# Reworked tail of the output projection: matmul order in the last column block, and how mean square, weighting, scaling and residual are split between engines

A Trainium2 kernel in raw Bass, reviewed for correctness before it was run.

## The reference

~~~python
import jax, jax.numpy as jnp
from jax import lax
import numpy as np
D_MODEL = 2048
BATCH = 1
SEQ = 256
DEPTH = 1
GRID_W = 64
NA_HEAD_DIM = 64
NA_WIDTH = D_MODEL // 2
NA_HEADS = NA_WIDTH // NA_HEAD_DIM
NA_WIN_ROWS = 8
NA_WIN_COLS = 16
HG_KEY_DIM = 128
HG_VAL_DIM = 128
HG_WIDTH = D_MODEL // 2
HG_HEADS = HG_WIDTH // HG_VAL_DIM
HG_KEY_WIDTH = HG_HEADS * HG_KEY_DIM
HG_CHUNK = 64
N_BRANCHES = 2
NORM_EPS = 1e-6
IN_COLS = 4 * NA_WIDTH + 3 * HG_KEY_WIDTH + 2 * HG_WIDTH + N_BRANCHES * D_MODEL
kernel_name = "hybrid_natten_hgrn2_gated_merge_encoder"
def _rmsnorm(x, w):
    xf = x.astype(jnp.float32)
    y = xf * lax.rsqrt(jnp.mean(xf * xf, axis=-1, keepdims=True) + NORM_EPS)
    return (y * w.astype(jnp.float32)).astype(x.dtype)
def _neighbourhood_attention(q, k, v, rpb):
    B, T, H, Dh = q.shape
    rows = T // GRID_W
    wr = min(NA_WIN_ROWS, rows)
    qg = q.reshape(B, rows, GRID_W, H, Dh)
    kg = k.reshape(B, rows, GRID_W, H, Dh)
    vg = v.reshape(B, rows, GRID_W, H, Dh)
    qc = jnp.arange(GRID_W)
    kc = jnp.arange(GRID_W)
    cs = jnp.clip(qc - NA_WIN_COLS // 2, 0, GRID_W - NA_WIN_COLS)
    col_mask = (kc[None, :] >= cs[:, None]) & (kc[None, :] < cs[:, None] + NA_WIN_COLS)
    col_idx = jnp.clip(kc[None, :] - qc[:, None] + NA_WIN_COLS - 1, 0, 2 * NA_WIN_COLS - 2)
    scale = Dh ** -0.5
    def row_block(r):
        rs = jnp.clip(r - wr // 2, 0, rows - wr)
        kb = lax.dynamic_slice_in_dim(kg, rs, wr, axis=1)
        vb = lax.dynamic_slice_in_dim(vg, rs, wr, axis=1)
        qr = lax.dynamic_index_in_dim(qg, r, axis=1, keepdims=False)
        s = jnp.einsum('bqhd,bjkhd->bhqjk', qr, kb).astype(jnp.float32) * scale
        row_idx = rs + jnp.arange(wr) - r + NA_WIN_ROWS - 1
        bias = rpb[:, row_idx][:, :, col_idx]
        s = s + jnp.transpose(bias, (0, 2, 1, 3)).astype(jnp.float32)[None]
        s = jnp.where(col_mask[None, None, :, None, :], s, -jnp.inf)
        p = jax.nn.softmax(s.reshape(B, H, GRID_W, wr * GRID_W), axis=-1).astype(v.dtype)
        return jnp.einsum('bhqn,bnhd->bqhd', p, vb.reshape(B, wr * GRID_W, H, Dh))
    o = lax.map(row_block, jnp.arange(rows))
    return jnp.transpose(o, (1, 0, 2, 3, 4)).reshape(B, T, H, Dh)
def _gated_linear_scan(q, k, v, log_f):
    B, T, H, Dk = q.shape
    Dv = v.shape[-1]
    C = HG_CHUNK
    N = T // C
    def to_chunks(a):
        return a.reshape(B, N, C, H, a.shape[-1]).transpose(1, 0, 3, 2, 4)
    causal = jnp.tril(jnp.ones((C, C), dtype=bool))
    def step(S, inp):
        qb, kb, vb, gb = inp
        A = jnp.cumsum(gb, axis=2)
        diff = A[:, :, :, None, :] - A[:, :, None, :, :]
        decay = jnp.exp(jnp.where(causal[:, :, None], diff, -jnp.inf))
        scores = jnp.sum(qb[:, :, :, None, :] * kb[:, :, None, :, :] * decay, axis=-1)
        o = jnp.einsum('bhts,bhsv->bhtv', scores, vb) + \
            jnp.einsum('bhtd,bhdv->bhtv', qb * jnp.exp(A), S)
        A_last = A[:, :, -1, :]
        S = jnp.exp(A_last)[..., None] * S + \
            jnp.einsum('bhsd,bhsv->bhdv', kb * jnp.exp(A_last[:, :, None, :] - A), vb)
        return S, o
    S0 = jnp.zeros((B, H, Dk, Dv), jnp.float32)
    _, o = lax.scan(step, S0, (to_chunks(q), to_chunks(k), to_chunks(v), to_chunks(log_f)))
    return o.transpose(1, 0, 3, 2, 4).reshape(B, T, H, Dv)
def _hgrn2_bidirectional(q, f_fwd, f_bwd, i, lb):
    q = q.astype(jnp.float32)
    i = i.astype(jnp.float32)
    def gates(fl, lbd):
        fl = fl.astype(jnp.float32)
        f = lbd + (1.0 - lbd) * jax.nn.sigmoid(fl)
        return jnp.log(f), (1.0 - lbd) * jax.nn.sigmoid(-fl)
    lf_f, k_f = gates(f_fwd, lb[0])
    lf_b, k_b = gates(f_bwd, lb[1])
    o_fwd = _gated_linear_scan(q, k_f, i, lf_f)
    flip = lambda a: jnp.flip(a, axis=1)
    o_bwd = flip(_gated_linear_scan(flip(q), flip(k_b), flip(i), flip(lf_b)))
    return o_fwd + o_bwd
def setup_inputs(seed: int = 0) -> dict:
    key = jax.random.key(seed)
    ks = jax.random.split(key, 11)
    f32 = jnp.float32
    nrm = lambda k, s: jax.random.normal(k, s, f32)
    x = nrm(ks[0], (BATCH, SEQ, D_MODEL))
    norm_pre_w = 1.0 + 0.02 * nrm(ks[1], (DEPTH, D_MODEL))
    w_in = nrm(ks[2], (DEPTH, D_MODEL, IN_COLS)) * D_MODEL ** -0.5
    b_gate = 0.02 * nrm(ks[3], (DEPTH, N_BRANCHES * D_MODEL))
    na_rel_bias = 0.1 * nrm(ks[4], (DEPTH, NA_HEADS, 2 * NA_WIN_ROWS - 1, 2 * NA_WIN_COLS - 1))
    hg_lb_logits = 0.5 * nrm(ks[5], (DEPTH + 1, 2, HG_KEY_WIDTH))
    hg_norm_w = 1.0 + 0.02 * nrm(ks[6], (DEPTH, HG_WIDTH))
    w_branch = nrm(ks[7], (DEPTH, NA_WIDTH + HG_WIDTH, D_MODEL)) * NA_WIDTH ** -0.5
    w_out = nrm(ks[8], (DEPTH, D_MODEL, D_MODEL)) * D_MODEL ** -0.5
    norm_post_w = 1.0 + 0.02 * nrm(ks[9], (DEPTH, D_MODEL))
    return {"x": x, "norm_pre_w": norm_pre_w, "w_in": w_in, "b_gate": b_gate,
            "na_rel_bias": na_rel_bias, "hg_lb_logits": hg_lb_logits, "hg_norm_w": hg_norm_w,
            "w_branch": w_branch, "w_out": w_out, "norm_post_w": norm_post_w}
def reference(x, norm_pre_w, w_in, b_gate, na_rel_bias, hg_lb_logits, hg_norm_w, w_branch, w_out, norm_post_w):
    B, T, _ = x.shape
    lb_all = jnp.cumsum(jax.nn.softmax(hg_lb_logits.astype(jnp.float32), axis=0), axis=0)
    splits = [int(s) for s in np.cumsum([NA_WIDTH] * 4 + [HG_KEY_WIDTH] * 3 + [HG_WIDTH] * 2)]
    for l in range(DEPTH):
        xn = _rmsnorm(x, norm_pre_w[l])
        h = xn @ w_in[l]
        na_q, na_k, na_v, na_z, hg_q, hg_ff, hg_fb, hg_i, hg_z, gate_pre = jnp.split(h, splits, axis=-1)
        ha = lambda a: a.reshape(B, T, NA_HEADS, NA_HEAD_DIM)
        o_a = _neighbourhood_attention(ha(na_q), ha(na_k), ha(na_v), na_rel_bias[l]).reshape(B, T, NA_WIDTH)
        o_a = o_a * jax.nn.silu(na_z)
        hk = lambda a: a.reshape(B, T, HG_HEADS, HG_KEY_DIM)
        lb = lb_all[l].reshape(2, HG_HEADS, HG_KEY_DIM)
        o_b = _hgrn2_bidirectional(hk(hg_q), hk(hg_ff), hk(hg_fb), hg_i.reshape(B, T, HG_HEADS, HG_VAL_DIM), lb)
        o_b = _rmsnorm(o_b, hg_norm_w[l].reshape(HG_HEADS, HG_VAL_DIM)).reshape(B, T, HG_WIDTH).astype(x.dtype)
        o_b = o_b * jax.nn.silu(hg_z)
        g = jax.nn.sigmoid(gate_pre + b_gate[l])
        g_a, g_b = jnp.split(g, N_BRANCHES, axis=-1)
        y = g_a * (o_a @ w_branch[l, :NA_WIDTH]) + g_b * (o_b @ w_branch[l, NA_WIDTH:])
        x = x + _rmsnorm(y @ w_out[l], norm_post_w[l])
    return x
_drawn_inputs = setup_inputs
def setup_inputs(seed=0):
    import zlib
    import numpy as np
    out = dict(_drawn_inputs(seed))
    spreads = {}
    factors = {'b_gate': 8.0, 'na_rel_bias': 12.269, 'hg_norm_w': 11.446, 'norm_post_w': 11.275}
    for name, (base, spread) in spreads.items():
        noise = np.random.default_rng([zlib.crc32(name.encode()), seed]).standard_normal(out[name].shape)
        drawn = base * np.exp(spread * noise) if base else spread * noise
        out[name] = __import__('jax').numpy.asarray(drawn.astype(out[name].dtype))
    for name, factor in factors.items():
        out[name] = (out[name] * factor).astype(out[name].dtype)
    return out
~~~

## The kernel before

This version passed the check below.

Parts that the change does not touch are left out, as marked.

~~~python
from contextlib import ExitStack
import concourse.bass as bass
from concourse import mybir
ALU = mybir.AluOpType
ACT = mybir.ActivationFunctionType
AX = mybir.AxisListType
F32 = mybir.dt.float32
F32R = mybir.dt.float32r
U32 = mybir.dt.uint32
P = 128
T = 256
D = 2048
KT = D // P
NG = 8
GRID_W = 64
ROWS = T // GRID_W
HEAD = 64
WIN_C = 16
HALF_W = GRID_W // 2
SQ = 32
BAND = 3 * SQ
SEEN = 5 * SQ
EPS = 1e-6
NEG = -1e30
IN_SLOTS = 10
TAIL_GATES = (24, 25, 27, 28, 29, 30, 26, 31)
I_SLOTS = (30, 31)
TAIL = len(TAIL_GATES)
PRE_BLOCKS = 4
N_PRE = 4 * PRE_BLOCKS
M_IN = NG * IN_SLOTS + TAIL
N_IN = N_PRE + M_IN
N_BR = D // P
LAST_BLOCK = 3
RAW = 4
HALVES = 4
SHARED_BLOCKS = ((0, 2), (0, 3), (1, 2))
LEVELS = 8
EARLY_LEVELS, LATE_LEVELS = (0, 1, 2), (3, 4, 5, 6)
STRIP = 32
WARM_UP = 6
KEEP_WARM = 2
FIRST_K = 4
NSLOT_Q, NSLOT_K, NSLOT_Z, NSLOT_F, NSLOT_B, NSLOT_HQ, NSLOT_G0, NSLOT_G1, NSLOT_G2, NSLOT_HZ = range(10)
COL_TILE = {NSLOT_Q: 0, NSLOT_K: 8, NSLOT_Z: 24, NSLOT_F: 40, NSLOT_B: 48, NSLOT_HQ: 32, NSLOT_HZ: 64}
V_TILE, I_TILE, GATE_TILE = 16, 56, 72
V_HOME, I_HOME = 3, 5
# ... lines 48 to 61 left out
def encoder_layer(nc, x, norm_pre_w, w_in, b_gate, band_bias, hg_lb_logits, hg_norm_w, w_branch,
# ... lines 63 to 66 left out
    with ExitStack() as ctx:
        def sb(name, shape, dt=F32):
            return ctx.enter_context(nc.sbuf_tensor(name, shape, dt))
        def sem(name):
            return ctx.enter_context(nc.semaphore(name))
# ... lines 72 to 116 left out
        psum = ctx.enter_context(nc.psum_tensor("psum", [P, 8, 512], F32))
# ... lines 118 to 176 left out
        tail_landed, block_sq, out_taken = sem("tail_landed"), sem("block_sq"), sem("out_taken")
        fin_step, msq2_ready, rstd2_ready = sem("fin_step"), sem("msq2_ready"), sem("rstd2_ready")
        out_ready, pool_out_ready, out_stored = sem("out_ready"), sem("pool_out_ready"), sem("out_stored")
        scaled = sem("scaled")
        def wait(engine, semaphore, value):
            if isinstance(value, int) and value <= 0:
                return
            engine.wait_ge(semaphore, value)
        def grid_rows(ap, t):
            return ap[0].rearrange("(r u c) d -> u c r d", r=ROWS, u=2)[t]
        def store(engine, t, c):
            engine.dma_start(grid_rows(out, t)[:, :, c * 512:(c + 1) * 512],
                             o_tok[:, t, c * 512:(c + 1) * 512]).then_inc(out_stored, 16)
        def made(g, s):
            return g * IN_SLOTS + (s + 1)
        def raw_count(n4, r):
            return n4 * 16 + (16 if r > 1 else 0)
        def place(g, s):
            n = g * IN_SLOTS + (N_PRE + s)
            return n, n % RAW, raw_count(n // RAW, n % RAW)
        def early_place(n):
            return n, n % RAW, raw_count(n // RAW, n % RAW)
        def token_tiles(home, c, t):
            first = big[:, 12 * c + home, t * P:(t + 1) * P]
            return bass.AP(first.tensor, first.offset, [list(first.ap[0]), [3 * T, 4], [1, P]])
        def by_columns(ap):
            return ap.rearrange("p (c r) -> p r c", r=ROWS)
        def by_rows(ap):
            return ap.rearrange("p (r c) -> p r c", r=ROWS)
        def turned_square(r, j):
            before, behind = r == 0 and j == 0, r == 2 and j == 3
            u0, halves = (1, 1) if before else (0, 1 if behind else 2)
            key_square = (j + r - 1) % 4
            src = prob[SQ * j:SQ * (j + 1), 0:SQ]
            src = bass.AP(src.tensor, src.offset + u0 * BAND + r * SQ,
                          [list(src.ap[0]), [2 * BAND, 2], [BAND, halves], [1, SQ]])
            kt, column = (0, 4) if before else (1, 0) if behind else (0, j)
            dst = prob_t[SQ * key_square:SQ * (key_square + 1), 0, kt, SQ * column:SQ * (column + 1)]
            dst = bass.AP(dst.tensor, dst.offset, [list(dst.ap[0]), [2 * SEEN, 2], [SEEN + SQ, halves], [1, SQ]])
            return dst, src
        def at(ap, i):
            if isinstance(i, int):
                return ap[:, i]
            return ap[:, bass.ds(i, 1)].rearrange("p a b -> p (a b)")
        def block_columns(ap, c):
            return ap[:, 512 * c:512 * (c + 1)] if isinstance(c, int) else ap[:, bass.ds(c * 512, 512)]
        def column(ap, i):
            return ap[:, i:i + 1] if isinstance(i, int) else ap[:, bass.ds(i, 1)]
        def both_tiles(ap):
            return bass.AP(ap.tensor, ap.offset, [list(ap.ap[0]), [3 * P, 2], [1, P]])
        blk = ctx.enter_context(nc.Block())
        @blk.sync
        def _(sp):
            def load(r, src, n):
                wait(sp, lo_ready, n * 2 - 2 * RAW + 2)
                dst = raw[:, r, :]
                k = src.shape[1]
                sp.dma_start(dst.rearrange("p (k c) -> p k c", k=k), src).then_inc(raw_landed[r], 16)
            def load_bias(g):
                wait(sp, s_taken, g)
                sp.dma_start(bias[:, :, :].rearrange("p a k -> p (a k)"), band_bias[g]).then_inc(bias_landed, 16)
            def time_order(g):
                if g == 0:
                    sp.wait_ge(block_taken, 2 * PRE_BLOCKS)
                wait(sp, hg_out, g - 1)
# ... lines 242 to 247 left out
            def group(g):
                for s in range(IN_SLOTS):
                    if s == 1:
                        load_bias(g)
                    if s == 4:
                        time_order(g)
                    col = g + COL_TILE[s] if s in COL_TILE else g * 3 + (GATE_TILE + s - NSLOT_G0)
                    n, r, _ = place(g, s)
                    load(r, w_in_v[:, :, col * P:col * P + P], n)
            def load_x(first_k, last_k, t, landed):
                cols = slice(first_k * P, last_k * P)
                sp.dma_start(x_tok[:, t, cols], grid_rows(x, t)[:, :, cols]).then_inc(landed, 16)
            def early(n):
                c, r = n // 4, n % 4
                col = (V_TILE if c < 2 else I_TILE) * P + (c % 2) * 512
# ... lines 263 to 302 left out
        def _(pool):
# ... lines 304 to 321 left out
            pool.wait_ge(msq_ready, 1)
            nc.gpsimd.tensor_tensor(rstd, msq, neg_half.to_broadcast([P, 2]), ALU.pow).then_inc(rstd_ready, 1)
            def set_ones(g):
                if g == 0:
                    pool.wait_ge(act_ready, KT // 2)
                wait(pool, dec_ready, g * LEVELS)
                nc.gpsimd.memset(hg[:, 2:4, :], 1.0).then_inc(ones_set, 1)
            def power(g):
                pool.wait_ge(ms_ready, g + 1)
                nc.gpsimd.tensor_tensor(hg_rst, hg_ms, neg_half.to_broadcast([P, 2]), ALU.pow).then_inc(rst_ready, 1)
            set_ones(0)
            for g in range(1, NG):
                set_ones(g)
                power(g - 1)
            power(NG - 1)
            def out_power(t):
                pool.wait_ge(msq2_ready, t + 1)
                nc.gpsimd.tensor_tensor(rstd[:, t:t + 1], msq[:, t:t + 1], neg_half, ALU.pow).then_inc(rstd2_ready, 1)
            def add_scaled(i):
                t, c = SHARED_BLOCKS[i]
                pool.wait_ge(scaled, i + 1)
                v = block_columns(o_tok[:, t, :], c)
                nc.gpsimd.tensor_tensor(v, v, block_columns(x_tok[:, t, :], c), ALU.add).then_inc(pool_out_ready, 1)
            out_power(0)
            add_scaled(0)
            out_power(1)
            add_scaled(1)
            add_scaled(2)
        @blk.scalar
        def _(act):
            def split_hi(n, r, landed, h):
                if isinstance(n, int) and n == 1:
                    for k in range(2):
                        act.wait_ge(first_landed[FIRST_K + 2 * h + k], 16)
                elif h == 0:
                    act.wait_ge(raw_landed[r], landed)
                wait(act, half_used, n * 2 + h - HALVES + 1)
                nc.scalar.activation(w_hi[:, (2 * r + h) % HALVES, :], raw[:, r, 1024 * h:1024 * (h + 1)],
                                     ACT.Copy).then_inc(hi_ready, 1)
            def split_tile(n, r, landed):
                split_hi(n, r, landed, 0)
                split_hi(n, r, landed, 1)
            def split_next(n, n4, r):
                r1, c1 = (r + 1) % RAW, n4 + (r + 1) // RAW
                split_tile(n + 1, r1, raw_count(c1, r1))
            def take_part(n, b):
                act.wait_ge(half_used, n * 2 + 2)
                nc.scalar.activation(part[:, b, :], ps_proj[b][:, T:2 * T], ACT.Copy).then_inc(part_ready, 1)
            def gate_tanh(i, g, s):
                act.wait_ge(tile_out, made(g, s))
                v = at(gates, i)
                nc.scalar.activation(v, v, ACT.Tanh, scale=0.5, bias=column(half_bg, i)).then_inc(gate_ready, 1)
            def tanh_half(v, g, s, semaphore):
                act.wait_ge(tile_out, made(g, s))
                nc.scalar.activation(v[0], v[1], ACT.Tanh, scale=0.5).then_inc(semaphore, 1)
            def exp_heads(g):
                act.wait_ge(max_ready, g + 1)
                for i in range(4):
                    v = prob[:, i * BAND:(i + 1) * BAND]
                    nc.scalar.activation(v, v, ACT.Exp, bias=nmax[:, i:i + 1],
                                         accum_out=rsum[:, i:i + 1]).then_inc(exp_ready, 1)
            def attention(g, s):
                if s == 3:
# ... lines 385 to 396 left out
            def out_square(g):
                act.wait_ge(hg_out, g + 1)
                for i in range(2):
                    nc.scalar.activation(o_sq[:, i * P:(i + 1) * P], ps_tr[:, i * P:(i + 1) * P], ACT.Square,
                                         accum_out=hg_ss[:, i:i + 1]).then_inc(ss_done, 1)
            def out_scale(g):
                act.wait_ge(rst_ready, g + 1)
                for i in range(2):
                    nc.scalar.activation(o_h[:, i * P:(i + 1) * P], ps_tr[:, i * P:(i + 1) * P], ACT.Copy,
                                         scale=hg_rst[:, i:i + 1]).then_inc(o_scaled, 1)
            def hgrn_hi(g):
                act.wait_ge(ob_ready, g + 1)
                nc.scalar.activation(at(branch_hl, g + NG)[:, 0:T], o_h, ACT.Copy).then_inc(ob_hi, 1)
            def previous(g, s):
                if s == 0:
                    tanh_half((hth, hz), g - 1, NSLOT_HZ, hz_tanh)
                    act.wait_ge(oa_ready, g)
                    nc.scalar.activation(at(branch_hl, g - 1)[:, 0:T], na_th, ACT.Copy).then_inc(oa_hi, 1)
                if s == 6:
                    out_square(g - 1)
# ... lines 417 to 429 left out
            def first_split_hi(k):
                act.wait_ge(first_landed[k], 16)
                nc.scalar.activation(w_hi[:, k // 2, 512 * (k % 2):512 * (k % 2) + 512],
                                     raw[:, 0, 512 * k:512 * (k + 1)],
                                     ACT.Copy).then_inc(hi_ready if k % 2 else first_w_hi, 1)
            def first_hi(t):
                act.wait_ge(xt_done, t + 1)
                for k in range(2):
                    nc.scalar.activation(x_hl[:, k, t * P:(t + 1) * P], first_turned[t][:, k * P:(k + 1) * P], ACT.Copy,
                                         scale=norm_w[:, k:k + 1]).then_inc(xhi_ready, 1)
            def x_hi(k):
                act.wait_ge(xt_done, k // 2 + 2)
                nc.scalar.activation(x_hl[:, k, 0:T], turn_bank[k // 2][:, (k % 2) * T:(k % 2 + 1) * T], ACT.Copy,
                                     scale=norm_w[:, k:k + 1]).then_inc(xhi_ready, 1)
            def square(side):
                wait(act, ss_ready, 2 * side)
                for t in range(2):
# ... lines 447 to 449 left out
                    nc.scalar.activation(squares[t], x_tok[:, t, side * (D // 2):(side + 1) * (D // 2)], ACT.Square,
                                         accum_out=ssq[:, 2 * side + t:2 * side + t + 1]).then_inc(ss_ready, 1)
            def take_block(c):
                act.wait_ge(half_used, 8 * (c + 1))
                if c == 0:
                    act.wait_ge(rstd_ready, 1)
                for t in range(2):
                    src = bank[4 + 2 * (c % 2) + t].rearrange("p (g c) -> p g c", g=4)
                    nc.scalar.activation(token_tiles(V_HOME if c < 2 else I_HOME, c % 2, t), src, ACT.Copy,
                                         scale=rstd[:, t:t + 1]).then_inc(block_taken, 1)
            def act_hi(i):
                act.wait_ge(xs_ready, i + 1)
                nc.scalar.activation(act_hl[:, 2 * i:2 * i + 2, 0:T], x_pair[i % 2], ACT.Copy).then_inc(act_hi_ready, 1)
            rows = ((0, hg_lb_logits.rearrange("l d (h c) -> (l d h) c", c=P)),
                    (32, b_gate.rearrange("o (h c) -> (o h) c", c=P)),
# ... lines 465 to 468 left out
            act.wait_ge(norm_turned, 1)
            nc.scalar.activation(norm_w, ps_norm, ACT.Copy).then_inc(norm_ready, 1)
            act.wait_ge(norm_ready, 1)
            for t in range(2):
# ... lines 473 to 482 left out
            act.wait_ge(vec_turned, 1)
            nc.scalar.activation(vec[:, 0:72], ps_vec, ACT.Copy).then_inc(vec_ready, 1)
            square(0)
            for h in range(2):
# ... lines 487 to 512 left out
            def take_branch(n, b, j):
                act.wait_ge(half_used, n * 2 + 1)
                wait(act, y_sum, j)
                nc.scalar.activation(part[:, 0, :], ps_proj[b][:, T:2 * T], ACT.Copy).then_inc(part_ready, 1)
                act.wait_ge(half_used, n * 2 + 2)
                nc.scalar.activation(part[:, 1, :], ps_lvl[b][:, T:2 * T], ACT.Copy).then_inc(part_ready, 1)
            def split_y(j, b):
                act.wait_ge(y_sum, j + 1)
                nc.scalar.activation(at(act_hl, j)[:, 0:T], y_sums[b], ACT.Copy,
                                     scale=0.5).then_inc(y_hi, 1)
            act.wait_ge(tile_out, M_IN)
            act.wait_ge(pv_done, NG)
            act.dma_start(post_w, norm_post_w.partition_broadcast(P)).then_inc(tail_landed, 16)
            for r in range(RAW):
                split_next(N_IN + r, N_IN // RAW, r)
                if r:
                    split_y(r - 1, (r - 1) % 2)
                take_branch(N_IN + r, r % 2, r)
            for jj in range(1, N_BR // RAW):
                for r in range(RAW):
                    n = jj * RAW + (N_IN + r)
                    split_next(n, jj + N_IN // RAW, r)
                    split_y(jj * RAW + (r - 1), (r - 1) % 2)
                    take_branch(n, r % 2, jj * RAW + r)
            split_y(N_BR - 1, 1)
            for t in range(2):
                act.dma_start(x_tok[:, t, :], grid_rows(x, t)).then_inc(tail_landed, 16)
            def block_square(c, t, early=0):
                act.wait_ge(half_used, c * (2 * RAW) + (2 * (N_IN + N_BR + RAW) - early))
                nc.scalar.activation(hg[:, 2 * t:2 * t + 2, :].rearrange("p a b -> p (a b)"), at(psum, c * 2 + t),
                                     ACT.Square, accum_out=column(ssq, c + 4 * t)).then_inc(block_sq, 1)
            for c in range(0, LAST_BLOCK):
                for r in range(RAW):
                    split_next(c * RAW + (N_IN + N_BR + r), c + (N_IN + N_BR) // RAW, r)
                for t in range(2):
                    block_square(c, t)
                act.wait_ge(block_sq, c * 2 + 2)
            for r in range(RAW - 1):
                split_next(LAST_BLOCK * RAW + N_IN + N_BR + r, LAST_BLOCK + (N_IN + N_BR) // RAW, r)
            def scale(i):
                t, c = SHARED_BLOCKS[i]
                act.wait_ge(rstd2_ready, t + 1)
                nc.scalar.activation(block_columns(o_tok[:, t, :], c), bank[c * 2 + t], ACT.Copy,
                                     scale=rstd[:, t:t + 1]).then_inc(scaled, 1)
            block_square(LAST_BLOCK, 0, early=1)
            act.wait_ge(out_taken, 6)
            scale(0)
            block_square(LAST_BLOCK, 1)
            act.wait_ge(out_taken, 7)
            scale(1)
            scale(2)
            for i, (t, c) in enumerate(SHARED_BLOCKS):
                act.wait_ge(pool_out_ready, i + 1)
                store(act, t, c)
        @blk.vector
        def _(dve):
            take_s = Steps(take_step, LEVELS - 2)
            na_s, hg_s, ob_s = Steps(na_step, 3), Steps(hg_step, 2 * 2 + 1 + 2 * (LEVELS - 1)), Steps(ob_step, 1)
            def split_lo(n, r, h):
                dve.wait_ge(hi_ready, n * 2 + h + 1)
                i = (2 * r + h) % HALVES
                nc.vector.tensor_tensor(w_lo[:, i, :], raw[:, r, 1024 * h:1024 * (h + 1)],
                                        w_hi[:, i, :].bitcast(F32), ALU.subtract).then_inc(lo_ready, 1)
            def split_tile(n, r):
                split_lo(n, r, 0)
                split_lo(n, r, 1)
            def split_next(n, r):
                split_tile(n + 1, (r + 1) % RAW)
            def take_tile(g, s, dst):
                b = s % 2
                dve.wait_ge(part_ready, made(g, s))
                src, prt = ps_proj[b][:, 0:T], part[:, b, :]
                if dst is f_in or dst is suf_b or dst is hq:
                    dst, src, prt = by_rows(dst), by_columns(src), by_columns(prt)
                nc.vector.tensor_tensor(dst, src, prt, ALU.add).then_inc(tile_out, 1)
            def scores_and_max(g, near):
                dve.wait_ge(s_done, g + 1)
# ... lines 590 to 593 left out
                nc.vector.scalar_tensor_tensor(out=prob.rearrange("p (a k) -> p a k", a=2), in0=ps_scores,
                                               scalar=HEAD ** -0.5, in1=bias[:, :, :],
                                               op0=ALU.mult, op1=ALU.add).then_inc(s_taken, 1)
                if near:
                    take_near(3)
# ... lines 599 to 626 left out
            def gate_constants(v, keep, key, semaphore, g, direction):
# ... lines 628 to 631 left out
                hg_s.done(nc.vector.tensor_scalar(keep, v, column(half_open, i), column(mid, i), ALU.mult, ALU.add))
            def sides(left, right, half, left_at=0, right_at=None, spread=1):
                start = left.offset + left_at
                step = right.offset + (half if right_at is None else right_at) - start
                return bass.AP(left.tensor, start, [list(left.ap[0]), [2 * half, T // (2 * half)], [step, 2], [spread, half]])
            def grow(half, taken=None):
                if taken is not None:
                    take_s.settle(dve)
# ... lines 640 to 644 left out
                hg_s.done(nc.vector.tensor_tensor(sides(suf_b, pre_f, half), sides(suf_b, pre_f, half),
                                                  sides(suf_b, pre_f, half, half, half - 1, 0), ALU.mult))
            def decayed(g, level, taken=None):
                half = 1 << level
                hg_s.settle(dve)
# ... lines 650 to 729 left out
            def mean_square(g):
                dve.wait_ge(ss_done, g * 2 + 2)
                nc.vector.tensor_scalar(hg_ms, hg_ss, 1.0 / P, EPS, ALU.mult, ALU.add).then_inc(ms_ready, 1)
            def hgrn_out(g):
                ob_s.begin(g)
# ... lines 735 to 769 left out
            def gate_set_up():
# ... lines 771 to 774 left out
                nc.vector.tensor_scalar(half_bg, vec[:, 32:64], 0.5, None, ALU.mult)
                nc.vector.tensor_scalar(half_hgw, vec[:, 64:72], 0.5, None, ALU.mult).then_inc(vec_ready, 1)
                dve.wait_ge(lbe_ready, 1)
                link(nc.vector.tensor_tensor(lb_r, lb0, lb1, ALU.add))
# ... lines 779 to 818 left out
            def rstd_set_up():
                dve.wait_ge(ss_ready, 4)
                link(nc.vector.tensor_tensor(ssum, ssq[:, 0:2], ssq[:, 2:4], ALU.add))
                nc.vector.tensor_scalar(msq, ssum, 1.0 / D, EPS, ALU.mult, ALU.add).then_inc(msq_ready, 1)
            def make_turner():
                dve.wait_ge(rstd_ready, 1)
# ... lines 825 to 828 left out
            def scale_pair(i):
# ... lines 830 to 832 left out
                nc.vector.tensor_tensor(v, x_hl[:, 2 * i:2 * i + 2, 0:T].bitcast(F32),
                                        x_hl[:, 2 * i:2 * i + 2, T:2 * T].bitcast(F32), ALU.add).then_inc(xs_step, 1)
                dve.wait_ge(xs_step, i + 1)
                nc.vector.tensor_tensor(v, v, rows, ALU.mult).then_inc(xs_ready, 1)
# ... lines 837 to 840 left out
            def first_split_lo(k):
                dve.wait_ge(hi_ready if k % 2 else first_w_hi, k // 2 + 1)
                half = slice(512 * (k % 2), 512 * (k % 2) + 512)
                nc.vector.tensor_tensor(w_lo[:, k // 2, half], raw[:, 0, 512 * k:512 * (k + 1)],
                                        w_hi[:, k // 2, half].bitcast(F32),
                                        ALU.subtract).then_inc(lo_ready if k % 2 else first_w_lo, 1)
            dve.wait_ge(norm_ready, 1)
            for t in range(2):
# ... lines 849 to 893 left out
            def merge(b, j):
                ya, yb = hz, hth
                for i, (y, ps) in enumerate(((ya, ps_proj[b]), (yb, ps_lvl[b]))):
                    dve.wait_ge(part_ready, j * 2 + (M_IN + i + 1))
                    nc.vector.tensor_tensor(y, ps[:, 0:T], part[:, i, :], ALU.add).then_inc(y_step, 1)
                for i, y in enumerate((ya, yb)):
                    dve.wait_ge(y_step, j * 4 + i + 1)
                    nc.vector.scalar_tensor_tensor(out=y, in0=at(gates, j + N_BR * i), scalar=1.0, in1=y,
                                                   op0=ALU.add, op1=ALU.mult).then_inc(y_step, 1)
                dve.wait_ge(y_step, j * 4 + 4)
                nc.vector.tensor_tensor(y_sums[b], ya, yb, ALU.add).then_inc(y_sum, 1)
            def split_y(j, b):
                dve.wait_ge(y_hi, j + 1)
                nc.vector.scalar_tensor_tensor(out=at(act_hl, j)[:, T:2 * T], in0=y_sums[b], scalar=0.5,
                                               in1=at(act_hl, j)[:, 0:T].bitcast(F32), op0=ALU.mult,
                                               op1=ALU.subtract).then_inc(y_ready, 1)
            for r in range(RAW):
                split_next(N_IN + r, r)
                if r:
                    split_y(r - 1, (r - 1) % 2)
                merge(r % 2, r)
            for jj in range(1, N_BR // RAW):
                for r in range(RAW):
                    split_next(jj * RAW + (N_IN + r), r)
                    split_y(jj * RAW + (r - 1), (r - 1) % 2)
                    merge(r % 2, jj * RAW + r)
            split_y(N_BR - 1, 1)
            def weigh(c, t):
                dve.wait_ge(block_sq, c * 2 + t + 1)
                nc.vector.tensor_tensor(at(psum, c * 2 + t), at(psum, c * 2 + t),
                                        block_columns(post_w, c), ALU.mult).then_inc(out_taken, 1)
            for c in range(0, LAST_BLOCK):
                for r in range(RAW):
                    split_next(c * RAW + (N_IN + N_BR + r), r)
                dve.wait_ge(tail_landed, 3 * 16)
                for t in range(2):
                    weigh(c, t)
            for r in range(RAW - 1):
                split_next(LAST_BLOCK * RAW + N_IN + N_BR + r, r)
            def out_mean_square(t):
                dve.wait_ge(block_sq, 2 * LAST_BLOCK + t + 1)
                nc.vector.tensor_reduce(ssum[:, t:t + 1], ssq[:, 4 * t:4 * t + 4], AX.X, ALU.add).then_inc(fin_step, 1)
                dve.wait_ge(fin_step, t + 1)
                nc.vector.tensor_scalar(msq[:, t:t + 1], ssum[:, t:t + 1], 1.0 / D, EPS, ALU.mult,
                                        ALU.add).then_inc(msq2_ready, 1)
            def add_residual(t, c):
                nc.vector.scalar_tensor_tensor(out=block_columns(o_tok[:, t, :], c), in0=bank[c * 2 + t],
                                               scalar=rstd[:, t:t + 1],
                                               in1=block_columns(x_tok[:, t, :], c), op0=ALU.mult,
                                               op1=ALU.add).then_inc(out_ready, 1)
            out_mean_square(0)
            weigh(LAST_BLOCK, 0)
            dve.wait_ge(rstd2_ready, 1)
            dve.wait_ge(out_taken, 6)
            for c in (0, 1):
                add_residual(0, c)
            out_mean_square(1)
            weigh(LAST_BLOCK, 1)
            dve.wait_ge(rstd2_ready, 2)
            for c in (0, 1, 3):
                if c == 3:
                    dve.wait_ge(out_taken, 8)
                add_residual(1, c)
        @blk.tensor
        def _(pe):
            def project(n, r, sums, operand, between):
                def half(h):
                    return (2 * r + h) % HALVES, [(8 * h + kk, slice(kk * P, (kk + 1) * P)) for kk in range(8)]
                whole = sums[0] is sums[1]
                for h in range(2):
                    pe.wait_ge(hi_ready, n * 2 + h + 1)
                    if h == 1 and not whole:
                        between()
                    i, blocks = half(h)
                    for k, w in blocks:
                        nc.tensor.matmul(sums[h][:, :], w_hi[:, i, w], operand[:, k, :], start=k == 0 if whole else k % 8 == 0,
                                         stop=False, skip_group_check=True)
                if whole:
                    between()
                for h in range(2):
                    pe.wait_ge(lo_ready, n * 2 + h + 1)
                    i, blocks = half(h)
                    for k, w in blocks:
                        ins = nc.tensor.matmul(sums[h][:, 0:T], w_lo[:, i, w], operand[:, k, 0:T], start=False,
                                               stop=k == KT - 1 if whole else k % 8 == 7, skip_group_check=True)
                    ins.then_inc(half_used, 1)
            def turned(k, t):
                if k < 2:
                    return first_turned[t][:, k * P:(k + 1) * P]
                c = (k % 2) * T + t * P
                return turn_bank[k // 2][:, c:c + P]
            def turn_x(first_k, last_k, t, landed):
                pe.wait_ge(landed, 16)
                for k in range(first_k, last_k):
                    ins = nc.tensor.transpose(turned(k, t), x_tok[:, t, k * P:(k + 1) * P], block[:, 0, :])
                    if k == 1 or (t == 1 and k % 2 == 1):
                        ins.then_inc(xt_done, 1)
            def warm(count):
                for _ in range(count):
                    nc.tensor.matmul(ps_proj[1][:, 0:P], ones[:, :], ones[:, :], start=True, stop=True)
            def first_products(k, t):
                hi, lo = x_hl[:, k, t * P:(t + 1) * P], x_hl[:, k, T + t * P:T + (t + 1) * P]
                w = slice((k % 2) * 512, (k % 2 + 1) * 512)
                pe.wait_ge(hi_ready if k % 2 else first_w_hi, k // 2 + 1)
                pe.wait_ge(xn_ready, 2 * t + 2 if k < 2 else k + 3)
                nc.tensor.matmul(bank[4 + t], hi, w_hi[:, k // 2, w], start=(k == 0), stop=False)
                nc.tensor.matmul(bank[4 + t], lo, w_hi[:, k // 2, w], start=False, stop=False)
                pe.wait_ge(lo_ready if k % 2 else first_w_lo, k // 2 + 1)
                return nc.tensor.matmul(bank[4 + t], hi, w_lo[:, k // 2, w], start=False, stop=False)
            def first_tile():
# ... lines 1004 to 1006 left out
                for k in range(2):
                    for t in range(2):
                        ins = first_products(k, t)
                ins.then_inc(half_used, 1)
                for t in range(2):
                    turn_x(FIRST_K, 8, t, x_landed[0][t])
                for k in range(2, FIRST_K):
                    for t in range(2):
                        ins = first_products(k, t)
                ins.then_inc(half_used, 1)
            def early_tile(n):
                c, r = n // 4, n % 4
                for h in range(2):
# ... lines 1020 to 1035 left out
                    for t in range(2):
                        sums = bank[4 + 2 * (c % 2) + t]
                        for kk in range(2):
# ... lines 1039 to 1043 left out
                            ins = nc.tensor.matmul(sums, lo, w_hi[:, i, w], start=False, stop=(k == KT - 1))
                    ins.then_inc(half_used, 1)
            def both_scores(g):
                pe.wait_ge(tile_out, made(g, NSLOT_K))
# ... lines 1048 to 1164 left out
            for t in range(TAIL):
                n, r, _ = place(NG, t)
                pe.wait_ge(tile_out, made(NG, t - 2))
                project(n, r, [ps_proj[t % 2]] * 2, act_hl,
                        lambda: previous(NG, t - 1) if t else attention(NG - 1, IN_SLOTS - 1))
            previous(NG, TAIL - 1)
            def branch(n, r, j):
                if isinstance(j, int) and j < 2:
                    pe.wait_ge(tile_out, M_IN - 1 + j)
                else:
                    pe.wait_ge(y_sum, j - 1)
                project(n, r, [ps_proj[r % 2], ps_lvl[r % 2]], branch_hl, lambda: pe.wait_ge(ob_lo, NG))
            pe.wait_ge(oa_lo, NG)
            for r in range(RAW):
                branch(N_IN + r, r, r)
            for jj in range(1, N_BR // RAW):
                for r in range(RAW):
                    branch(jj * RAW + (N_IN + r), r, jj * RAW + r)
            def out_sums(c, t, r, h):
                for kk in range(2):
                    k = 4 * r + 2 * h + kk
                    w, i = slice(kk * 512, (kk + 1) * 512), (2 * r + h) % HALVES
                    hi, lo = act_hl[:, k, t * P:(t + 1) * P], act_hl[:, k, T + t * P:T + (t + 1) * P]
                    o = at(psum, c * 2 + t)
                    nc.tensor.matmul(o, hi, w_hi[:, i, w], start=(k == 0), stop=False)
                    nc.tensor.matmul(o, hi, w_lo[:, i, w], start=False, stop=False)
                    ins = nc.tensor.matmul(o, lo, w_hi[:, i, w], start=False, stop=(k == KT - 1))
                return ins
            def column_block(c):
                for r in range(RAW):
                    for h in range(2):
                        pe.wait_ge(lo_ready, c * (2 * RAW) + (2 * (N_IN + N_BR + r) + h + 1))
                        pe.wait_ge(y_ready, 4 * r + 2 * h + 2)
                        if not (c is LAST_BLOCK and r == RAW - 1):
                            for t in range(2):
                                ins = out_sums(c, t, r, h)
                            ins.then_inc(half_used, 1)
            for c in range(0, LAST_BLOCK):
                column_block(c)
            column_block(LAST_BLOCK)
            for t in range(2):
                for h in range(2):
                    ins = out_sums(LAST_BLOCK, t, RAW - 1, h)
                ins.then_inc(half_used, 1)
def banded(rel_bias):
    import numpy as np
    q = np.arange(T).reshape(2, P).T[:, :, None]
    k = q // SQ * SQ - SQ + np.arange(BAND)
    q_col, q_row, k_col, k_row = q // ROWS, q % ROWS, k // ROWS, k % ROWS
    first = np.clip(q_col - WIN_C // 2, 0, GRID_W - WIN_C)
    seen = (k_col >= first) & (k_col < first + WIN_C)
    value = rel_bias[0][:, k_row - q_row + 7, np.where(seen, k_col - q_col + WIN_C - 1, 0)]
    return np.where(seen, value, np.float32(NEG)).reshape(NG, 2, P, 2 * BAND).transpose(0, 2, 1, 3).reshape(NG, P, 4 * BAND)
_INS = ["x", "norm_pre_w", "w_in", "b_gate", "band_bias", "hg_lb_logits", "hg_norm_w", "w_branch", "w_out",
        "norm_post_w"]
def kernel(**inputs):
    import numpy as _np
    import concourse.bacc as _bacc
    from concourse.bass_utils import run_bass_kernel_spmd as _run
    inputs["band_bias"] = banded(inputs.pop("na_rel_bias"))
    nc = _bacc.Bacc("TRN2", target_bir_lowering=False, num_devices=1)
    arrays, args = {}, []
    for name in _INS:
        a = _np.ascontiguousarray(inputs[name])
        arrays[f"in_{name}"] = a
        args.append(nc.dram_tensor(f"in_{name}", a.shape, mybir.dt.from_np(a.dtype), kind="ExternalInput").ap())
    out = nc.dram_tensor("out_0", (1, T, D), F32, kind="ExternalOutput").ap()
    encoder_layer(nc, *args, out)
    r = _run(nc, [arrays], core_ids=[0])
    return r.results[0]["out_0"]
~~~

## The change

The change shortens the kernel's tail. In the last column block the tensor engine finishes all of token tile 0 before the second half of token tile 1, so tile 0's normalisation overlaps the remaining matmuls. The last block is weighted from PSUM straight into `o_tok`, so the multiply no longer waits for the square. The `1/D` factor moves into the Square activation, and the sums of the first three blocks plus `EPS` are prepared early, which leaves one add per tile before the power.

~~~diff
--- before.py
+++ after.py
@@ -213,8 +213,12 @@
             kt, column = (0, 4) if before else (1, 0) if behind else (0, j)
             dst = prob_t[SQ * key_square:SQ * (key_square + 1), 0, kt, SQ * column:SQ * (column + 1)]
             dst = bass.AP(dst.tensor, dst.offset, [list(dst.ap[0]), [2 * SEEN, 2], [SEEN + SQ, halves], [1, SQ]])
             return dst, src
+        def block_used(c, t):
+            if c == LAST_BLOCK:
+                return 2 * (N_IN + N_BR + RAW * LAST_BLOCK + RAW // 2) + t + 1
+            return 2 * (N_IN + N_BR + RAW * (c + 1))
         def at(ap, i):
             if isinstance(i, int):
                 return ap[:, i]
             return ap[:, bass.ds(i, 1)].rearrange("p a b -> p (a b)")
@@ -343,10 +347,10 @@
                 v = block_columns(o_tok[:, t, :], c)
                 nc.gpsimd.tensor_tensor(v, v, block_columns(x_tok[:, t, :], c), ALU.add).then_inc(pool_out_ready, 1)
             out_power(0)
             add_scaled(0)
+            add_scaled(1)
             out_power(1)
-            add_scaled(1)
             add_scaled(2)
         @blk.scalar
         def _(act):
             def split_hi(n, r, landed, h):
@@ -536,12 +540,13 @@
                     take_branch(n, r % 2, jj * RAW + r)
             split_y(N_BR - 1, 1)
             for t in range(2):
                 act.dma_start(x_tok[:, t, :], grid_rows(x, t)).then_inc(tail_landed, 16)
-            def block_square(c, t, early=0):
-                act.wait_ge(half_used, c * (2 * RAW) + (2 * (N_IN + N_BR + RAW) - early))
+            def block_square(c, t):
+                act.wait_ge(half_used, block_used(c, t))
                 nc.scalar.activation(hg[:, 2 * t:2 * t + 2, :].rearrange("p a b -> p (a b)"), at(psum, c * 2 + t),
-                                     ACT.Square, accum_out=column(ssq, c + 4 * t)).then_inc(block_sq, 1)
+                                     ACT.Square, scale=D ** -0.5,
+                                     accum_out=column(ssq, c + 4 * t)).then_inc(block_sq, 1)
             for c in range(0, LAST_BLOCK):
                 for r in range(RAW):
                     split_next(c * RAW + (N_IN + N_BR + r), c + (N_IN + N_BR) // RAW, r)
                 for t in range(2):
@@ -551,16 +556,16 @@
                 split_next(LAST_BLOCK * RAW + N_IN + N_BR + r, LAST_BLOCK + (N_IN + N_BR) // RAW, r)
             def scale(i):
                 t, c = SHARED_BLOCKS[i]
                 act.wait_ge(rstd2_ready, t + 1)
-                nc.scalar.activation(block_columns(o_tok[:, t, :], c), bank[c * 2 + t], ACT.Copy,
+                v = block_columns(o_tok[:, t, :], c)
+                nc.scalar.activation(v, v if c == LAST_BLOCK else bank[c * 2 + t], ACT.Copy,
                                      scale=rstd[:, t:t + 1]).then_inc(scaled, 1)
-            block_square(LAST_BLOCK, 0, early=1)
-            act.wait_ge(out_taken, 6)
+            block_square(LAST_BLOCK, 0)
+            act.wait_ge(out_taken, 7)
             scale(0)
+            scale(1)
             block_square(LAST_BLOCK, 1)
-            act.wait_ge(out_taken, 7)
-            scale(1)
             scale(2)
             for i, (t, c) in enumerate(SHARED_BLOCKS):
                 act.wait_ge(pool_out_ready, i + 1)
                 store(act, t, c)
@@ -929,27 +934,35 @@
                 for t in range(2):
                     weigh(c, t)
             for r in range(RAW - 1):
                 split_next(LAST_BLOCK * RAW + N_IN + N_BR + r, r)
+            def weigh_last(t):
+                dve.wait_ge(half_used, block_used(LAST_BLOCK, t))
+                nc.vector.tensor_tensor(block_columns(o_tok[:, t, :], LAST_BLOCK), bank[2 * LAST_BLOCK + t],
+                                        block_columns(post_w, LAST_BLOCK), ALU.mult).then_inc(out_taken, 1)
             def out_mean_square(t):
                 dve.wait_ge(block_sq, 2 * LAST_BLOCK + t + 1)
-                nc.vector.tensor_reduce(ssum[:, t:t + 1], ssq[:, 4 * t:4 * t + 4], AX.X, ALU.add).then_inc(fin_step, 1)
-                dve.wait_ge(fin_step, t + 1)
-                nc.vector.tensor_scalar(msq[:, t:t + 1], ssum[:, t:t + 1], 1.0 / D, EPS, ALU.mult,
+                nc.vector.tensor_tensor(msq[:, t:t + 1], ssum[:, t:t + 1], ssq[:, 4 * t + 3:4 * t + 4],
                                         ALU.add).then_inc(msq2_ready, 1)
             def add_residual(t, c):
-                nc.vector.scalar_tensor_tensor(out=block_columns(o_tok[:, t, :], c), in0=bank[c * 2 + t],
+                v = block_columns(o_tok[:, t, :], c)
+                nc.vector.scalar_tensor_tensor(out=v, in0=v if c == LAST_BLOCK else bank[c * 2 + t],
                                                scalar=rstd[:, t:t + 1],
                                                in1=block_columns(x_tok[:, t, :], c), op0=ALU.mult,
                                                op1=ALU.add).then_inc(out_ready, 1)
+            for t in range(2):
+                nc.vector.tensor_reduce(msq[:, t:t + 1], ssq[:, 4 * t:4 * t + 3], AX.X, ALU.add).then_inc(fin_step, 1)
+            dve.wait_ge(fin_step, 2)
+            nc.vector.tensor_scalar(ssum, msq, EPS, None, ALU.add).then_inc(fin_step, 1)
+            weigh_last(0)
+            dve.wait_ge(fin_step, 3)
             out_mean_square(0)
-            weigh(LAST_BLOCK, 0)
             dve.wait_ge(rstd2_ready, 1)
             dve.wait_ge(out_taken, 6)
             for c in (0, 1):
                 add_residual(0, c)
+            weigh_last(1)
             out_mean_square(1)
-            weigh(LAST_BLOCK, 1)
             dve.wait_ge(rstd2_ready, 2)
             for c in (0, 1, 3):
                 if c == 3:
                     dve.wait_ge(out_taken, 8)
@@ -1194,19 +1207,22 @@
                 for r in range(RAW):
                     for h in range(2):
                         pe.wait_ge(lo_ready, c * (2 * RAW) + (2 * (N_IN + N_BR + r) + h + 1))
                         pe.wait_ge(y_ready, 4 * r + 2 * h + 2)
-                        if not (c is LAST_BLOCK and r == RAW - 1):
+                        if not (c is LAST_BLOCK and r >= RAW // 2):
                             for t in range(2):
                                 ins = out_sums(c, t, r, h)
                             ins.then_inc(half_used, 1)
+                        elif c is LAST_BLOCK:
+                            ins = out_sums(c, 0, r, h)
+                return ins
             for c in range(0, LAST_BLOCK):
                 column_block(c)
-            column_block(LAST_BLOCK)
-            for t in range(2):
+            column_block(LAST_BLOCK).then_inc(half_used, 1)
+            for r in range(RAW // 2, RAW):
                 for h in range(2):
-                    ins = out_sums(LAST_BLOCK, t, RAW - 1, h)
-                ins.then_inc(half_used, 1)
+                    ins = out_sums(LAST_BLOCK, 1, r, h)
+            ins.then_inc(half_used, 1)
 def banded(rel_bias):
     import numpy as np
     q = np.arange(T).reshape(2, P).T[:, :, None]
     k = q // SQ * SQ - SQ + np.arange(BAND)
~~~

## The check

The check is the build for the chip, then a run in the instruction-level simulator with its race detector on. The run must end, and the outputs must be finite and agree with the reference within bounds. The ways it can end:

A. it passes
B. a data race: two accesses to the same memory (SBUF, PSUM or DRAM) that nothing orders, a PSUM bank conflict among them
C. a semaphore race: a wait that different increments can meet, or an increment or clear that is not ordered with a wait and can change what the wait sees
D. deadlock or hang: instructions wait on each other for ever, whether the build finds the cycle, the simulator stops, or the run times out
E. NaN or inf turns up in an output or on the way
F. wrong values: finite, but they differ from the reference by more than the check allows
G. a read of memory that was never written or still holds another tile's data, or an access out of bounds
H. the build refuses the kernel: no space, an operand or instruction that the hardware rules do not allow, or a check of the builder such as low-precision accumulation
I. the chip stops the program with an error

## The review, before the run

**half_used counts.** Output tiles are n = 120..135. Blocks 0 to 2 end at 2·132 = 264, and `block_used(c, t)` for c < 3 equals the old expression. In block 3, r = 0 and 1 give four increments, reaching 268. Tile 0's last matmul gives 269 and tile 1's gives 270. `block_used(3, t)` is 2·134 + t + 1, so it matches.

The last weight split, n = 135 and h = 1, waits for 270 + 1 − 4 + 1 = 268. That is reached before r = 2 needs its weights, so there is no deadlock. Nothing rewrites the four weight halves while tile 1 reads them again.

**PE order.** The `lo_ready` and `y_ready` waits for r = 2 and 3 precede tile 0's matmuls, and tile 1's follow in program order. `start` at k = 0 and `stop` at k = 15 remain correct per bank. `column_block(LAST_BLOCK)` returns an instruction without an earlier increment.

**Mean square.** `weigh(2, 1)` already waited for `block_sq` 6, so both reductions see finished columns. `fin_step` 2 orders the reductions before the `EPS` add. `fin_step` 3 orders that add before `msq` is overwritten. `block_sq` 7 and 8 cover columns 3 and 7. Scaling by `D ** -0.5` inside the square gives sum/D within fp32 rounding.

**o_tok.** `weigh_last(0)` is the seventh `out_taken` increment. ACT waits for 7 before `scale(1)` reads that slice. `add_residual(1, 3)` waits for 8. Pool waits for `scaled`, and the stores wait for `pool_out_ready`. The visible `out_ready` order is unchanged. Any aliasing of `o_tok` is in omitted lines, but DVE has already waited on late PE and ACT work.

**Pool order.** `add_scaled(1)` before `out_power(1)` needs only `rstd2_ready` 1 and `out_taken` 7. Neither depends on `out_power(1)`, so there is no cycle.

**PSUM banks 6 and 7: the least trusted place.** ACT executes `act.wait_ge(half_used, block_used(c, t))` and Square reads `at(psum, 6)`. DVE executes `dve.wait_ge(half_used, block_used(LAST_BLOCK, t))`, and its multiply reads `bank[2 * LAST_BLOCK + t]`, also bank 6. Both are released by the same value, 269.

No semaphore runs between the two reads. DVE's wait for `block_sq` 7 comes after its multiply, in `out_mean_square(0)`. ACT's wait for `out_taken` 7 comes after its Square. Both read all 128 partitions and 512 columns, and both engines are likely to be idle at the wait, so overlap is probable.

Tile 1 repeats this at 270 on bank 7. `block_square(LAST_BLOCK, 1)` and `weigh_last(1)` are also mutually unordered.

The old `weigh` waited for `block_sq`, which serialised the pair. Sending the result to SBUF removes the write-after-read hazard on the bytes, but not the shared bank. The Trainium skill, "PSUM — Partial Sum Buffer", states that a ScalarE read against a VectorE read of the same bank and quadrant collides, even though neither writes.

The remaining tail pairs use different banks. `scale(0)` uses bank 4 against DVE's 0 and 2, and `scale(2)` uses bank 5 against 1 and 3. The visible old code shows no unordered same-bank pair of ACT and DVE.

The remaining doubt is whether the race detector counts two reads. If it flags only pairs with a write, every other suspicion closes and the kernel passes.

**Operands.** The three-column reduction, the `[P, 1]` add and the scalar add with `None` use forms already present in the kernel. Each instruction has at most one PSUM tensor input.

Chances: A 0.39, B 0.54, C 0.01, D 0.01, E 0.01, F 0.01, G 0.01, H 0.01, I 0.01.

Forecast: B

## The result

The version failed with a data race.

~~~text
PsumBankConflict: PSUM bank conflict (core 0): Activation READ(psum) and the earlier DVE READ(psum) both use PSUM bank 6, partitions 0-31, and nothing orders them: the earlier instruction is DVE instruction #1072 and engine Activation is only synchronized with DVE instructions through #1068. Two engines may not access one 2048-byte PSUM bank within the same 32-partition quadrant at the same time, reads included and whether or not their bytes overlap (here partitions 0-127 on DVE and 0-127 on Activation): the bank is one single-ported RAM per partition and the hardware does not arbitrate. On trn2 the NEFF runs to completion and NRT reports TRAINIUM_NC_ERROR_TYPE_PSUM_COLLISION (NRT_EXEC_COMPLETED_WITH_ERR, code 1004), a colliding read can return corrupted data and a colliding Activation or DVE write is mostly dropped; measured for every pairing of a PE write, an Activation read or write and a DVE read or write in one block, clean across quadrants and across banks. Order the two with a semaphore wait, or put them on different banks. (neuron-cc's scheduler fences such pairs, in a pass concourse does not run; Tile serializes the accesses to each PSUM bank.)
Prior Instruction I-3934 : DVE TensorTensor wait:S[half_used]>=269 out=[dt.float32@big_set+5632:[[8192, 128], [1, 512]]] in=[dt.float32@psum_set+3072:[[4096, 128], [1, 512]], dt.float32@wide_set+1536:[[2048, 128], [1, 512]]] op=AluOpType.mult  update:S[out_taken]++1
Current Instruction I-1836 : ACT Activation wait:S[half_used]>=269 out=[dt.float32@hg_set:[[3328, 128], [1, 512]], dt.float32@small2_set+35:[[64, 128], [1, 1]]] in=[dt.float32@psum_set+3072:[[4096, 128], [1, 512]], 0, 0.02209708691207961, 0] func=ActivationFunctionType.Square  update:S[block_sq]++1
~~~

## The repair

A later version passed the same check. Against the failing version:

~~~diff
--- before.py
+++ after.py
@@ -930,44 +930,44 @@
             for c in range(0, LAST_BLOCK):
                 for r in range(RAW):
                     split_next(c * RAW + (N_IN + N_BR + r), r)
                 dve.wait_ge(tail_landed, 3 * 16)
                 for t in range(2):
                     weigh(c, t)
             for r in range(RAW - 1):
                 split_next(LAST_BLOCK * RAW + N_IN + N_BR + r, r)
             def weigh_last(t):
-                dve.wait_ge(half_used, block_used(LAST_BLOCK, t))
+                dve.wait_ge(block_sq, 2 * LAST_BLOCK + t + 1)
                 nc.vector.tensor_tensor(block_columns(o_tok[:, t, :], LAST_BLOCK), bank[2 * LAST_BLOCK + t],
                                         block_columns(post_w, LAST_BLOCK), ALU.mult).then_inc(out_taken, 1)
             def out_mean_square(t):
                 dve.wait_ge(block_sq, 2 * LAST_BLOCK + t + 1)
                 nc.vector.tensor_tensor(msq[:, t:t + 1], ssum[:, t:t + 1], ssq[:, 4 * t + 3:4 * t + 4],
                                         ALU.add).then_inc(msq2_ready, 1)
             def add_residual(t, c):
                 v = block_columns(o_tok[:, t, :], c)
                 nc.vector.scalar_tensor_tensor(out=v, in0=v if c == LAST_BLOCK else bank[c * 2 + t],
                                                scalar=rstd[:, t:t + 1],
                                                in1=block_columns(x_tok[:, t, :], c), op0=ALU.mult,
                                                op1=ALU.add).then_inc(out_ready, 1)
             for t in range(2):
                 nc.vector.tensor_reduce(msq[:, t:t + 1], ssq[:, 4 * t:4 * t + 3], AX.X, ALU.add).then_inc(fin_step, 1)
             dve.wait_ge(fin_step, 2)
             nc.vector.tensor_scalar(ssum, msq, EPS, None, ALU.add).then_inc(fin_step, 1)
-            weigh_last(0)
             dve.wait_ge(fin_step, 3)
             out_mean_square(0)
+            weigh_last(0)
             dve.wait_ge(rstd2_ready, 1)
             dve.wait_ge(out_taken, 6)
             for c in (0, 1):
                 add_residual(0, c)
+            out_mean_square(1)
             weigh_last(1)
-            out_mean_square(1)
             dve.wait_ge(rstd2_ready, 2)
             for c in (0, 1, 3):
                 if c == 3:
                     dve.wait_ge(out_taken, 8)
                 add_residual(1, c)
         @blk.tensor
         def _(pe):
             def project(n, r, sums, operand, between):
                 def half(h):
~~~

## Which parts matter

Each of these was run through the same check:

- only the part of the repair at lines 939 to 939 (from `dve.wait_ge(half_used, block_used(LAST_BLOCK, t))`) of the failing version: passed the check
- only the part of the repair at lines 956 to 959 (from `weigh_last(0)`) of the failing version: failed with a data race, as before
- only the part of the repair at lines 963 to 964 (from `weigh_last(1)`) of the failing version: failed with a data race, as before

## Why

**The fault.** Two engines read the same PSUM bank in the last column block, and nothing orders them. ACT runs `act.wait_ge(half_used, block_used(c, t))` and then squares `at(psum, c * 2 + t)`. DVE runs `dve.wait_ge(half_used, block_used(LAST_BLOCK, t))` and then multiplies `bank[2 * LAST_BLOCK + t]`. For c = 3 and t = 0 both are bank 6.

**The arithmetic.** `N_IN` is 16 + 88 = 104 and `N_BR` is 16, so `block_used(LAST_BLOCK, 0)` is 2·(104 + 16 + 12 + 2) + 1 = 269. Both printed instructions carry `wait:S[half_used]>=269`, and both read `psum_set+3072`, which is 6·512 floats. One increment by the tensor engine releases both.

On DVE, the next wait for ACT is `block_sq` 7 in `out_mean_square(0)`, which stands after `weigh_last(0)`. On ACT, the next wait for DVE is `act.wait_ge(out_taken, 7)`, which stands after `block_square(LAST_BLOCK, 0)`. Neither covers the two reads. That is why the tool says that ACT is synchronized with DVE only through #1068, while the multiply is #1072.

The version before the change used `weigh`, which waits for `block_sq` at c * 2 + t + 1. It wrote its product back into PSUM, so the multiply had to follow the square. Sending the product to `o_tok` removed the hazard on the bytes, and the wait was replaced. The bank was still shared.

**What repairs it.** Line 939 now reads `dve.wait_ge(block_sq, 2 * LAST_BLOCK + t + 1)`. Three blocks of two squares give 6, so the values 7 and 8 are reached only when the squares of tiles 0 and 1 have finished. This line alone passed the check. It orders the reads in both tiles, so it cures the conflict and does not merely silence the checker. It closes no cycle: on ACT the square of tile 0 comes before the `out_taken` wait that needs the multiply of tile 0, and the square of tile 1 comes before every ACT wait that needs DVE to get past the multiply of tile 1. The price is that the square and the multiply of one tile no longer overlap.

**The two swaps.** Each was run alone and failed with a data race. Read from the code, each swap alone orders one tile, because `out_mean_square(t)` already waits for `block_sq` 7 + t:

- Moving `weigh_last(0)` behind `out_mean_square(0)` covers bank 6 and leaves bank 7 open.
- Moving `weigh_last(1)` behind `out_mean_square(1)` covers bank 7 and leaves bank 6 open.

By the same reading, both swaps together without line 939 would order both banks (not run). With line 939 in place the swaps are not needed for the check. They let the mean square, and so the power on Pool, start before the multiply.

**Not settled.** The printed message concerns bank 6 only. That bank 7 has the same fault follows from the code, and it fits the failure of the `weigh_last(0)` swap alone, but the messages of the partial runs are not printed. No timing was shown, so the gain or loss of either order is unknown.

## On a chip

It would probably do harm on a chip. The Trainium skill's page "PSUM — Partial Sum Buffer" reports that overlapping ScalarE and VectorE reads of one bank and quadrant raise the collision error (status 1004) on trn2, and that colliding reads mostly return wrong data, which here would spoil the mean square or the weighted block. Both reads are released by the same semaphore value, but no chip run of this kernel is shown.

## The review in hindsight

The review was right, and it named the pair of instructions, the bank and the semaphore value that the tool printed. The deciding step was to write down the wait in front of each read, "Both are released by the same value, 269", and then to place the nearest cross-engine waits: "DVE's wait for `block_sq` 7 comes after its multiply" and "ACT's wait for `out_taken` 7 comes after its Square." It also saw that the move to SBUF "removes the write-after-read hazard on the bytes, but not the shared bank."

It extended the finding to tile 1 and bank 7. The partial runs fit that, since repairing the order of one tile alone still failed.

Its one open doubt was "whether the race detector counts two reads", which kept A at 0.39. The run settles it: the message says "reads included".

## What to carry to other kernels

When a change moves an instruction's output out of PSUM, look at what its old wait protected besides the bytes. Two engines that only read one PSUM bank in the same quadrant still need an order between them, and the check reports such a pair. List the wait in front of every ACT and DVE access to a bank: if both wait only for the same matmul increment, and no earlier wait on either engine covers the other's access, they are unordered. When the pattern repeats per tile, check each tile, because ordering one can leave the others open.
